# A change to a kernel

A Trainium2 kernel in Tile. Each change is traced through the code before it is run; then its result is given, and at the end why.

## The inputs

From the reference program:

~~~python
D_MODEL = 1024
BATCH = 1
SEQ = 256
DEPTH = 2
DEC_BATCH = 8
DEC_SEQ = 4
PAST_LEN = 2048
PAGE_SIZE = 128
N_MIXERS = 2
N_CONV_LAYERS = (DEPTH + 1) // 2
N_NSA_LAYERS = DEPTH // 2
D_FF = 2816
CONV_W = 3
N_HEADS = 16
HEAD_DIM = D_MODEL // N_HEADS
N_KV_HEADS = 4
GROUP = N_HEADS // N_KV_HEADS
KV_W = N_KV_HEADS * HEAD_DIM
NSA_IN = N_HEADS * HEAD_DIM + 6 * KV_W + 3 * N_HEADS
L_CMP = 32
L_SEL = 64
TOP_N = 16
WINDOW = 512
Q_CHUNK = 16
NORM_EPS = 1e-6
FORCE_BONUS = 1e4
NEG = -1e30
kernel_name = "conv_nsa_macaron_hybrid_step"
_drawn_inputs = setup_inputs
def setup_inputs(seed: int = 0) -> dict:
    key = jax.random.key(seed)
    ks = iter(jax.random.split(key, 32))
    n_pages = PAST_LEN // PAGE_SIZE
    n_used = DEC_BATCH * n_pages
    n_phys = (n_used * 5) // 4
    wb = min(WINDOW, PAST_LEN)
    def nrm(shape, scale):
        return jax.random.normal(next(ks), shape, jnp.float32) * scale
    def gain(shape):
        return 1.0 + nrm(shape, 0.02)
    page_table = jax.random.permutation(next(ks), n_phys)[:n_used].astype(jnp.int32).reshape(DEC_BATCH, n_pages)
    return {
        "x_prompt": nrm((BATCH, SEQ, D_MODEL), 1.0),
        "x_sample": nrm((DEC_BATCH, DEC_SEQ, D_MODEL), 1.0),
        "state_conv": nrm((N_CONV_LAYERS, DEC_BATCH, CONV_W - 1, D_MODEL), 1.0),
        "cache_cmp_kv": nrm((N_NSA_LAYERS, n_phys, PAGE_SIZE, 2, N_KV_HEADS, HEAD_DIM), 1.0),
        "cache_sel_kv": nrm((N_NSA_LAYERS, n_phys, PAGE_SIZE, 2, N_KV_HEADS, HEAD_DIM), 1.0),
        "cache_win_kv": nrm((N_NSA_LAYERS, DEC_BATCH, wb, 2, N_KV_HEADS, HEAD_DIM), 1.0),
        "page_table": page_table,
        "norm_ffa": gain((DEPTH, D_MODEL)),
        "w_ffa_gu": nrm((DEPTH, D_MODEL, 2 * D_FF), D_MODEL ** -0.5),
        "w_ffa_down": nrm((DEPTH, D_FF, D_MODEL), D_FF ** -0.5),
        "norm_mix": gain((DEPTH, D_MODEL)),
        "norm_ffb": gain((DEPTH, D_MODEL)),
        "w_ffb_gu": nrm((DEPTH, D_MODEL, 2 * D_FF), D_MODEL ** -0.5),
        "w_ffb_down": nrm((DEPTH, D_FF, D_MODEL), D_FF ** -0.5),
        "w_conv_in": nrm((N_CONV_LAYERS, D_MODEL, 3 * D_MODEL), D_MODEL ** -0.5),
        "w_conv": nrm((N_CONV_LAYERS, CONV_W, D_MODEL), CONV_W ** -0.5),
        "w_conv_out": nrm((N_CONV_LAYERS, D_MODEL, D_MODEL), D_MODEL ** -0.5),
        "w_nsa_in": nrm((N_NSA_LAYERS, D_MODEL, NSA_IN), D_MODEL ** -0.5),
        "pe_cmp": nrm((N_NSA_LAYERS, L_CMP, HEAD_DIM), 0.1),
        "w_cmp_k1": nrm((N_NSA_LAYERS, L_CMP, HEAD_DIM, HEAD_DIM), (L_CMP * HEAD_DIM) ** -0.5),
        "w_cmp_k2": nrm((N_NSA_LAYERS, HEAD_DIM, HEAD_DIM), HEAD_DIM ** -0.5),
        "w_cmp_v1": nrm((N_NSA_LAYERS, L_CMP, HEAD_DIM, HEAD_DIM), (L_CMP * HEAD_DIM) ** -0.5),
        "w_cmp_v2": nrm((N_NSA_LAYERS, HEAD_DIM, HEAD_DIM), HEAD_DIM ** -0.5),
        "w_nsa_out": nrm((N_NSA_LAYERS, N_HEADS * HEAD_DIM, D_MODEL), (N_HEADS * HEAD_DIM) ** -0.5),
        "norm_final": gain((D_MODEL,)),
    }
def setup_inputs(seed=0):
    import zlib
    import numpy as np
    out = dict(_drawn_inputs(seed))
    spreads = {}
    factors = {'cache_sel_kv': 2.949,
     'norm_ffa': 4.115,
     'norm_ffb': 7.029,
     'pe_cmp': 13.178,
     'norm_final': 8.112,
     'w_cmp_v1': 4.313,
     'w_cmp_v2': 3.862}
    for name, (base, spread) in spreads.items():
        noise = np.random.default_rng([zlib.crc32(name.encode()), seed]).standard_normal(out[name].shape)
        drawn = base * np.exp(spread * noise) if base else spread * noise
        out[name] = __import__('jax').numpy.asarray(drawn.astype(out[name].dtype))
    for name, factor in factors.items():
        out[name] = (out[name] * factor).astype(out[name].dtype)
    return out
~~~

## The kernel

This version passes the check below. Parts that the changes do not touch are left out, as marked.

~~~python
from contextlib import ExitStack, contextmanager
import concourse.bass as bass
import concourse.tile as tile
from concourse import mybir
from concourse._compat import with_exitstack
F32 = mybir.dt.float32
F32R = mybir.dt.float32r
I32 = mybir.dt.int32
AF = mybir.ActivationFunctionType
OP = mybir.AluOpType
AX = mybir.AxisListType
PSUM = bass.MemoryType.PSUM
P = 128
D = 1024
KD = D // P
FF = 2816
NF = FF // P
NP = 256
NB = 8
NT = 4
NS = NB * NT
N = NP + NS
KV = 4
HD = 64
PAGE = 128
NPG = 16
FILL = 0.19
EPS = 1e-6
NEG = -1e30
SCALE = HD ** -0.5
N_IN = 2608
UE = NP + 2 + NB * (NT + 2)
RAW, SPLIT, PAGES = 5, 4, 3
V_FFA, V_MIX, V_FFB, V_FIN, V_CONV, V_PE = 0, 16, 32, 48, 56, 80
class Weights:
    AHEAD = 2
    def __init__(self, nc, raw, split, bufs):
        self.nc, self.raw, self.split, self.bufs = nc, raw, split, bufs
        self.chunks, self.units = [], []
        self.loaded = self.done = self.used = 0
        self.live = 0
        self.left = {}
        self.tiles, self.parts = {}, {}
        self.stop = None
    def chunk(self, loads, nk, cols):
        self.chunks.append((loads, nk, cols))
        return len(self.chunks) - 1
    def unit(self, c, view):
        self.units.append((c, view))
        self.left[c] = self.left.get(c, 0) + 1
    def load_ahead(self):
        end = len(self.chunks) if self.stop is None else self.stop
        while self.loaded < end and self.live < self.bufs:
            loads, nk, cols = self.chunks[self.loaded]
            t = self.raw.tile([P, 2048], F32, name="raw")
            v = t[:, :nk * cols].rearrange("p (k c) -> p k c", c=cols)
            for put, src in loads:
                self.nc.sync.dma_start(put(v), src)
            self.tiles[self.loaded] = v
            self.loaded += 1
            self.live += 1
    def convert(self):
        c, view = self.units[self.done]
        v = view(self.tiles[c])
        hi, lo = [self.split.tile([P, 1024], F32R, name=n) for n in ("whi", "wlo")]
        n = 1
        for x in v.shape[1:]:
            n *= x
        parts = []
        for t in (hi, lo):
            t = t[:, :n]
            if len(v.shape) == 4:
                t = t.rearrange("p (k a c) -> p k a c", a=v.shape[2], c=v.shape[3])
            else:
                t = t.rearrange("p (k c) -> p k c", c=v.shape[2])
            parts.append(t)
        self.nc.scalar.activation(parts[0], v, AF.Copy)
        self.nc.vector.tensor_sub(parts[1], v, parts[0])
        nk = v.shape[1]
        self.parts[self.done] = [t[:, :n].rearrange("p (k c) -> p k c", k=nk) for t in (hi, lo)]
        self.done += 1
        self.left[c] -= 1
        if not self.left[c]:
            del self.tiles[c]
            self.live -= 1
            self.load_ahead()
    def ahead(self):
        self.load_ahead()
        while self.done < len(self.units) and self.done <= self.used + self.AHEAD:
            if self.units[self.done][0] not in self.tiles:
                break
            self.convert()
    def next(self):
        self.ahead()
        r = self.parts.pop(self.used)
        self.used += 1
        return r
@with_exitstack
def tile_step(ctx, tc, x_prompt, x_sample, state_conv, cache_cmp, cache_sel, cache_win, page_table,
              norm_ffa, w_ffa_gu, w_ffa_down, norm_mix, norm_ffb, w_ffb_gu, w_ffb_down,
              w_conv_in, w_conv, w_conv_out, w_nsa_in, pe_cmp, w_cmp_k1, w_cmp_k2, w_cmp_v1, w_cmp_v2,
              w_nsa_out, norm_final,
              y_prompt, y_sample, conv_p, conv_s, cmp_p, cmp_s, sel_p, sel_s, win_p, win_s):
    nc = tc.nc
    const = ctx.enter_context(tc.tile_pool(name="const", bufs=1))
    raw = ctx.enter_context(tc.tile_pool(name="raw", bufs=RAW))
    split = ctx.enter_context(tc.tile_pool(name="split", bufs=SPLIT))
    tmp = ctx.enter_context(tc.tile_pool(name="tmp", bufs=1))
    ctx.enter_context(tc.manual_schedule())
    banks = {}
    @contextmanager
    def psum_banks(**counts):
        with tc.tile_pool(name="psum", bufs=2, space=PSUM) as pool:
            banks.update(pool=pool, **counts)
            yield
    def bank(name):
        return banks["pool"].tile([P, 512], F32, name=name, bufs=banks[name])
    def mmb():
        return bank("mm")
    def trb():
        return bank("tr")
    def accb():
        return bank("acc")
    def mm(out, lhsT, rhs, start, stop):
        nc.tensor.matmul(out, lhsT, rhs, start=start, stop=stop, skip_group_check=True)
    vec = const.tile([96, P], F32, name="vec")
    xp_in = x_prompt.rearrange("b (a p) d -> p (b a) d", p=P)
    xs_in = x_sample.rearrange("b t d -> (b t) d")
    xnat = raw.tile([P, 2048], F32, name="raw")
    xv = xnat.rearrange("p (a d) -> p a d", a=2)
    xsn = raw.tile([P, 2048], F32, name="raw")
    nc.sync.dma_start(xv, xp_in)
    nc.scalar.dma_start(xsn[:NS, :D], xs_in)
    for off, ap in ((V_FFA, norm_ffa), (V_MIX, norm_mix), (V_FFB, norm_ffb), (V_CONV, w_conv[0])):
        n = ap.shape[0] * KD
        nc.scalar.dma_start(vec[off:off + n, :], ap.rearrange("l (k p) -> (l k) p", p=P))
    nc.scalar.dma_start(vec[V_FIN:V_FIN + KD, :], norm_final.rearrange("(k p) -> k p", p=P))
    nc.scalar.dma_start(vec[V_PE:V_PE + 16, :], pe_cmp[0].rearrange("(a b) d -> a (b d)", b=2))
    st_in = raw.tile([P, 2048], F32, name="raw")[:16, :D]
    nc.scalar.dma_start(st_in, state_conv[0].rearrange("b w d -> (b w) d"))
    ptb = const.tile([P, P], I32, name="ptb")
    nc.scalar.dma_start(ptb, bass.AP(tensor=page_table.tensor, offset=page_table.offset, ap=[[0, P], [1, P]]))
    mid = ctx.enter_context(tc.tile_pool(name="mid", bufs=1))
    W2 = const.tile([P, HD], F32, name="W2")
    jp = const.tile([P, P], I32, name="jp")
    nc.gpsimd.iota(jp, pattern=[[1, P]], base=0, channel_multiplier=-1)
    ident = const.tile([P, P], F32, name="ident")
    nc.vector.tensor_scalar(ident, jp, 0.0, None, op0=OP.is_equal)
    ones = const.tile([P, P], F32, name="ones")
    nc.vector.memset(ones, 1.0)
    eps = const.tile([P, 1], F32, name="eps")
    nc.vector.memset(eps, EPS)
    def tr(out, in_):
        k = in_.shape[0]
        nc.tensor.transpose(out, in_, ident[:k, :k])
    W = Weights(nc, raw, split, RAW - 1)
    def cols_of(w2d, cols):
        v = w2d.rearrange("(k p) c -> p k c", p=P)
        return [(lambda t: t, v[:, :, cols:cols + 256])]
    def half(h):
        return lambda v: v[:, :, h * P:(h + 1) * P]
    def plan_ffn(gu, down):
        for f0, f1 in HALVES:
            for f in range(f0, f1, 2):
                g = W.chunk(cols_of(gu, f * P), KD, 256)
                u = W.chunk(cols_of(gu, FF + f * P), KD, 256)
                for h in range(2):
                    W.unit(g, half(h))
                    W.unit(u, half(h))
            m = (f1 - f0) // 2
            dv = down.rearrange("(k p) c -> p k c", p=P)
            for d in range(0, KD, 2):
                cs = [W.chunk([(lambda t: t, dv[:, f0 + i * m:f0 + (i + 1) * m, d * P:d * P + 256])], m, 256)
                      for i in range(2)]
                for h in range(2):
                    for c in cs:
                        W.unit(c, half(h))
    HALVES = ((0, 12), (12, 22))
    def plan_conv():
        for d in range(0, KD, 2):
            for part in (1, 2, 0):
                c = W.chunk(cols_of(w_conv_in[0], part * D + d * P), KD, 256)
                for h in range(2):
                    W.unit(c, half(h))
        for d in range(0, KD, 2):
            c = W.chunk(cols_of(w_conv_out[0], d * P), KD, 256)
            for h in range(2):
                W.unit(c, half(h))
    plan_ffn(w_ffa_gu[0], w_ffa_down[0])
    plan_conv()
    plan_ffn(w_ffb_gu[0], w_ffb_down[0])
    plan_ffn(w_ffa_gu[1], w_ffa_down[1])
    def plan_nsa():
        v = w_nsa_in[0].rearrange("(k p) c -> p k c", p=P)
        for t in range(6):
            c = W.chunk([(lambda t: t, v[:, :, D + t * 256:D + (t + 1) * 256])], KD, 256)
            for h in range(2):
                W.unit(c, half(h))
        c = W.chunk([(lambda t: t, v[:, :, D + 6 * 256:N_IN])], KD, 48)
        W.unit(c, lambda v: v)
        for pr in range(2):
            for gp in range(2):
                loads = []
                for kp in range(2):
                    c0 = (2 * pr + kp) * 256 + gp * P
                    loads.append((lambda t, kp=kp: t[:, :, kp * P:(kp + 1) * P], v[:, :, c0:c0 + P]))
                c = W.chunk(loads, KD, 256)
                for gg in range(2):
                    W.unit(c, lambda v, gg=gg: v.rearrange("p k (kp x) -> p k kp x", kp=2)[:, :, :, gg * HD:(gg + 1) * HD])
        W.attention = len(W.chunks)
        o = w_nsa_out[0].rearrange("(pr kp g d) c -> kp d pr g c", pr=2, kp=2, d=HD)
        for d in range(0, KD, 2):
            loads = []
            for kp in range(2):
                for pr in range(2):
                    loads.append((lambda t, kp=kp, pr=pr: t[kp * HD:(kp + 1) * HD, pr * 4:(pr + 1) * 4],
                                  o[kp, :, pr, :, d * P:d * P + 256]))
            c = W.chunk(loads, KD, 256)
            for h in range(2):
                W.unit(c, half(h))
        W.stop = W.attention
    plan_nsa()
    plan_ffn(w_ffb_gu[1], w_ffb_down[1])
    xT = const.tile([P, KD, N], F32, name="xT")
    xh = const.tile([P, KD, N], F32R, name="xh")
    xl = const.tile([P, KD, N], F32R, name="xl")
    ss = const.tile([P, N], F32, name="ss")
    vecT = const.tile([P, 96], F32, name="vecT")
    sT = const.tile([P, KD, 16], F32, name="sT")
    def vectors():
        pv = trb()
        tr(pv[:, :96], vec)
        nc.vector.tensor_copy(vecT, pv[:, :96])
        ps = trb()
        for d in range(KD):
            tr(ps[:, d * 16:(d + 1) * 16], st_in[:, d * P:(d + 1) * P])
        nc.vector.tensor_copy(sT, ps[:, :KD * 16].rearrange("p (d s) -> p d s", d=KD))
    def gated(d, v):
        g = vecT[:, v + d:v + d + 1]
        nc.scalar.activation(xh[:, d], xT[:, d], AF.Copy, scale=g)
        nc.vector.scalar_tensor_tensor(xl[:, d], xT[:, d], g, xh[:, d], op0=OP.mult, op1=OP.subtract)
        sq = tmp.tile([P, N], F32, name="sq", bufs=2)
        nc.scalar.activation(sq, xT[:, d], AF.Square)
        if d == 0:
            nc.gpsimd.tensor_copy(ss, sq)
        else:
            nc.gpsimd.tensor_add(ss, ss, sq)
    def token_factor():
        p = accb()
        mm(p[:, :N], ones, ss, True, True)
        r = tmp.tile([P, N], F32, name="rms")
        nc.scalar.activation(r, p[:, :N], AF.Sqrt, scale=1.0 / D, bias=eps)
        rB = tmp.tile([P, N], F32, name="rB")
        nc.vector.reciprocal(rB, r)
        return rB
    def product(p, ah, al, k0, nk, start, stop):
        hi, lo = W.next()
        o = p[:hi.shape[2], :N]
        for k in range(nk):
            s, e = start and k == 0, stop and k == nk - 1
            mm(o, hi[:, k], ah[:, k0 + k], s, False)
            mm(o, hi[:, k], al[:, k0 + k], False, False)
            mm(o, lo[:, k], ah[:, k0 + k], False, e)
    def products2(p0, p1, ah, al, late=2, between=None):
        u = [W.next(), W.next()]
        for ks in (range(KD - late), range(KD - late, KD)):
            for p, (hi, lo) in zip((p0, p1), u):
                for k in ks:
                    mm(p[:, :N], hi[:, k], ah[:, k], k == 0, False)
                    mm(p[:, :N], hi[:, k], al[:, k], False, False)
                    mm(p[:, :N], lo[:, k], ah[:, k], False, k == KD - 1)
            if ks[0] == 0 and between:
                between()
    waiting = []
    def later(n, f):
        waiting.append([n, f])
    def tick(cost):
        due = [w for w in waiting if w[0] <= 1]
        waiting[:] = [w for w in waiting if w[0] > 1]
        for w in waiting:
            w[0] -= 1
        for _, f in due:
            f()
        fill.step(cost)
    def flush():
        while waiting:
            tick(0)
    class Fill:
        def __init__(self):
            self.gen, self.owed, self.rate = None, 0.0, 0.0
        def step(self, cost):
            self.owed += cost * self.rate
            while self.gen is not None and self.owed > 0:
                try:
                    self.owed -= next(self.gen)
                except StopIteration:
                    self.gen = None
        def drain(self):
            self.owed = 1e9
            self.step(0)
    fill = Fill()
    def pair(work, name, n):
        return (work.tile([P, n, N], F32R, name=name + "h", bufs=1), work.tile([P, n, N], F32R, name=name + "l", bufs=1))
    def ffn(work, v_next):
        Ah, Al = pair(work, "A", 12)
        rB = None
        for f0, f1 in HALVES:
            nf = f1 - f0
            for f in range(nf):
                pg, pu = mmb(), mmb()
                if f0 == 0 and f == 0:
                    products2(pg, pu, xh, xl)
                    rB = token_factor()
                else:
                    product(pg, xh, xl, 0, KD, True, True)
                    tick(3.0)
                    product(pu, xh, xl, 0, KD, True, True)
                tick(3.0)
                t1 = work.tile([P, N], F32, name="t1")
                nc.vector.tensor_mul(t1, pg[:, :N], rB)
                s1 = work.tile([P, N], F32, name="s1")
                nc.scalar.activation(s1, t1, AF.Silu)
                t2 = work.tile([P, N], F32, name="t2")
                nc.vector.tensor_mul(t2, pu[:, :N], rB)
                a = work.tile([P, N], F32, name="a")
                nc.gpsimd.tensor_mul(a, s1, t2)
                def rest(f=f, a=a):
                    nc.scalar.activation(Ah[:, f], a, AF.Copy)
                    nc.vector.tensor_sub(Al[:, f], a, Ah[:, f])
                later(1, rest)
            m = nf // 2
            for d in range(KD):
                py = mmb()
                product(py, Ah, Al, 0, m, True, False)
                tick(2.2)
                product(py, Ah, Al, m, m, False, True)
                nc.vector.scalar_tensor_tensor(xT[:, d], py[:, :N], 0.5, xT[:, d], op0=OP.mult, op1=OP.add)
                if f1 == NF:
                    gated(d, v_next)
                tick(2.2)
    def conv_mixer(work, v_next):
        Ah, Al = pair(work, "A", 12)
        ust = work.tile([P, KD, 18], F32, name="ust", bufs=1)
        rB = None
        vals = {}
        def state(d):
            ue = work.tile([P, UE], F32, name="ue")
# ... lines 348 to 350 left out
            nc.vector.tensor_copy(us[:, :, 0:2], sT[:, d].rearrange("p (b w) -> p b w", w=2))
            nc.gpsimd.tensor_mul(ue[:, 2:NP + 2], cg[:, :NP], v[:, :NP])
            nc.gpsimd.tensor_mul(us[:, :, 2:], cg[:, NP:].rearrange("p (b t) -> p b t", t=NT),
                                 v[:, NP:].rearrange("p (b t) -> p b t", t=NT))
            later(1, lambda: taps(d, ue, us))
        def taps(d, ue, us):
            nc.vector.tensor_copy(ust[:, d, 0:2], ue[:, NP:NP + 2])
            nc.vector.tensor_copy(ust[:, d, 2:].rearrange("p (b w) -> p b w", w=2), us[:, :, NT:])
            wc = [vecT[:, V_CONV + i * KD + d:V_CONV + i * KD + d + 1] for i in range(3)]
            c = work.tile([P, UE], F32, name="cv")
            n = UE - 2
            nc.scalar.activation(c[:, :n], ue[:, :n], AF.Copy, scale=wc[0])
            nc.vector.scalar_tensor_tensor(c[:, :n], ue[:, 1:n + 1], wc[1], c[:, :n], op0=OP.mult, op1=OP.add)
            nc.vector.scalar_tensor_tensor(c[:, :n], ue[:, 2:n + 2], wc[2], c[:, :n], op0=OP.mult, op1=OP.add)
            vals["c", d] = c
        def gate(d):
            bg, c = vals[0, d], vals["c", d]
            a = work.tile([P, N], F32, name="a")
            nc.gpsimd.tensor_mul(a[:, :NP], bg[:, :NP], c[:, :NP])
            nc.gpsimd.tensor_mul(a[:, NP:].rearrange("p (b t) -> p b t", t=NT),
                                 bg[:, NP:].rearrange("p (b t) -> p b t", t=NT),
                                 c[:, NP + 2:].rearrange("p (b w) -> p b w", w=NT + 2)[:, :, :NT])
            later(1, lambda: parts(d, a))
        def parts(d, a):
            nc.scalar.activation(Ah[:, d], a, AF.Copy)
            nc.vector.tensor_sub(Al[:, d], a, Ah[:, d])
        for d0 in range(0, KD, 2):
            for part in (1, 2, 0):
                ps = {d: mmb() for d in (d0, d0 + 1)}
                if d0 == 0 and part == 1:
                    products2(ps[0], ps[1], xh, xl)
                    rB = token_factor()
                for d, p in ps.items():
                    if not (d0 == 0 and part == 1):
                        product(p, xh, xl, 0, KD, True, True)
                    t = work.tile([P, N], F32, name=("t1", "t2", "s1")[part])
                    nc.vector.tensor_mul(t, p[:, :N], rB)
                    vals[part, d] = t
                    if part == 2:
                        state(d)
                    if part == 0:
                        later(1, lambda d=d: gate(d))
                    tick(3.0)
        p0, p1 = mmb(), mmb()
        tick(0)
        products2(p0, p1, Ah, Al, late=2, between=flush)
        for d in range(KD):
            if d < 2:
                p = (p0, p1)[d]
            else:
                p = mmb()
                product(p, Ah, Al, 0, KD, True, True)
            nc.vector.tensor_add(xT[:, d], p[:, :N], xT[:, d])
            gated(d, v_next)
            tick(3.0)
        so = raw.tile([P, 2048], F32, name="raw")[:18, :D]
        for hb in range(2):
            ps = trb()
            for i in range(4):
                tr(ps[:18, i * P:(i + 1) * P], ust[:, hb * 4 + i])
            nc.scalar.activation(so[:, hb * 512:(hb + 1) * 512], ps[:18], AF.Copy)
        nc.scalar.dma_start(conv_p[0, 0], so[0:2])
        nc.scalar.dma_start(conv_s[0].rearrange("b w d -> (b w) d"), so[2:18])
    def final_out(work):
        rB = token_factor()
        yo = [raw.tile([P, 2048], F32, name="raw").rearrange("p (a d) -> p a d", a=2) for _ in range(2)]
        for d in range(KD):
            y = work.tile([P, N], F32, name="t1")
            nc.vector.scalar_tensor_tensor(y, xT[:, d], vecT[:, V_FIN + d:V_FIN + d + 1], rB, op0=OP.mult, op1=OP.mult)
            ps = trb()
            tr(ps[:, 0:P], y[:, 0:P])
            tr(ps[:, P:2 * P], y[:, P:2 * P])
            tr(ps[:NS, 2 * P:3 * P], y[:, 2 * P:])
            nc.scalar.activation(yo[0][:, :, d * P:(d + 1) * P], ps[:, :2 * P].rearrange("p (a d) -> p a d", a=2), AF.Copy)
            nc.vector.tensor_copy(yo[1][:NS, 0, d * P:(d + 1) * P], ps[:NS, 2 * P:3 * P])
        nc.sync.dma_start(y_prompt[0].rearrange("(a p) d -> p a d", p=P), yo[0])
        nc.scalar.dma_start(y_sample.rearrange("b t d -> (b t) d"), yo[1][:NS, 0])
    KcT = mid.tile([P, 2, NB, 64], F32, name="KcT")
    Vc = mid.tile([P, NB, KV * HD], F32, name="Vc")
    b1 = const.tile([P, 1], F32, name="b1")
    idxc = const.tile([P, 64], I32, name="idxc")
    idxs = const.tile([P, 32], I32, name="idxs")
    rows_c = cache_cmp[0].rearrange("n (q l) c k d -> (n q) (l c k d)", l=2)
    rows_s = cache_sel[0].rearrange("n (q l) c k d -> (n q) (l c k d)", l=4)
    GELU = AF.Gelu_apprx_tanh
    def indices():
        pi = const.tile([P, 1], I32, name="pi")
        nc.gpsimd.iota(pi, pattern=[[0, 1]], base=0, channel_multiplier=1)
        for step, idx, pages in ((64, idxc, 2), (32, idxs, 4)):
            for q in range(pages):
                sl = slice(q * step, (q + 1) * step)
                off = const.tile([P, 1], F32, name=f"off{step}")
                nc.vector.tensor_scalar(off[sl], pi[sl], float(-q * step), None, op0=OP.add)
                nc.vector.tensor_scalar(idx[sl], ptb[sl, q::pages], float(step), off[sl], op0=OP.mult, op1=OP.add)
    def gelu_hidden(H, w, pool):
        Hs = pool.tile([P, P], F32, name="Hs")
        nc.scalar.activation(Hs[:, :w], H[:, :w], GELU, bias=b1)
        return Hs
    def load_w1(pool):
        w = pool.tile([P, 16, P], F32, name="W1", bufs=1)
        for c, src in enumerate((w_cmp_k1, w_cmp_v1)):
            nc.scalar.dma_start(w[:, :, c * 64:(c + 1) * 64], src[0].rearrange("(a b) d e -> (b d) a e", b=2))
        return w
    def cmp_side(cw):
        W1 = load_w1(cw)
        nc.scalar.dma_start(W2[0:64], w_cmp_k2[0])
        nc.scalar.dma_start(W2[64:], w_cmp_v2[0])
        tiles = {}
        def load(i):
            if i < 64:
                tiles[i] = cw.tile([P, 1024], F32, name="rc", bufs=3)
                nc.gpsimd.indirect_dma_start(out=tiles[i], out_offset=None, in_=rows_c,
                                             in_offset=bass.IndirectOffsetOnAxis(ap=idxc[:, i:i + 1], axis=0))
        for i in range(2):
            load(i)
        yield 3.0
        pb = accb()
        for lp in range(16):
            mm(pb[:, 0:1], W1[:, lp], vecT[:, V_PE + lp:V_PE + lp + 1], lp == 0, lp == 15)
        nc.vector.tensor_copy(b1, pb[:, 0:1])
        yield 3.4
        for b in range(NB):
            for h in range(2):
                XT = [cw.tile([P, 2048], F32, name=f"xt{c}", bufs=1) for c in range(2)]
                for j in range(4):
                    i = b * 8 + h * 4 + j
                    load(i + 2)
                    t = cw.tile([P, 1024], F32, name="rd", bufs=2)
                    nc.scalar.activation(t.rearrange("p (x l d) -> p x l d", x=8, l=2),
                                         tiles.pop(i).rearrange("p (l x d) -> p x l d", x=8, l=2), AF.Copy)
                    for c in range(2):
                        ps = trb()
                        for kv in range(KV):
                            o = (c * KV + kv) * P
                            tr(ps[:, kv * P:(kv + 1) * P], t[:, o:o + P])
                        o = XT[c].rearrange("p (l k n) -> p k n l", l=16, k=KV)[:, :, j * 8:(j + 1) * 8]
                        v = ps.rearrange("p (k n l) -> p k n l", k=KV, n=8)
                        if c == 0:
                            nc.scalar.activation(o, v, AF.Copy)
                        else:
                            nc.vector.tensor_copy(o, v)
                        yield 0.55
                H = accb()
                for lp in range(16):
                    for c in range(2):
                        mm(H[c * 64:(c + 1) * 64, :P], W1[:, lp, c * 64:(c + 1) * 64],
                           XT[c][:, lp * P:(lp + 1) * P], lp == 0, lp == 15)
                    if lp % 2:
                        yield 0.54
                Hs = gelu_hidden(H, P, cw)
                yield 0.1
                z = accb()
                for kp in range(2):
                    mm(z[kp * 64:(kp + 1) * 64, 0:64], W2[0:64],
                       Hs[0:64].rearrange("e (pr kp n) -> e kp pr n", pr=2, kp=2)[:, kp], True, True)
                hs = slice(h * 32, (h + 1) * 32)
                for kv in range(KV):
                    mm(z[hs, 64 + kv * 64:128 + kv * 64], Hs[64:, kv * 32:(kv + 1) * 32], W2[64:], True, True)
                nc.vector.tensor_copy(KcT[:, :, b, hs], z[:, 0:64].rearrange("p (a n) -> p a n", a=2))
                nc.scalar.activation(Vc[hs, b], z[hs, 64:320], AF.Copy)
                yield 0.6
    def nsa(at, v_next):
        scope = [at]
        def A(name, shape, dt=F32):
            return at.tile(shape, dt, name=name, bufs=1)
        def T(name, shape, dt=F32, bufs=1):
            return scope[-1].tile(shape, dt, name=name, bufs=bufs)
        def big(n, name):
            return split.tile([P, 1024], F32R, name=name).bitcast(F32)[:, :n]
        enter = ExitStack()
        enter.enter_context(psum_banks(mm=4, tr=2, acc=2))
        tin = enter.enter_context(tc.tile_pool(name="tin", bufs=2))
# ... lines 523 to 539 left out
        def c_rows():
            for j, (sh, m) in enumerate(((6, 1), (5, 1), (4, 1), (2, 3), (0, 3), (2, 31), (3, 15))):
                ts(rI[:, j + 1:j + 2], rI[:, 0:1], sh, m, op0=OP.logical_shift_right, op1=OP.bitwise_and)
            nc.vector.tensor_copy(rF[:, 0:8], rI)
        def c_cols():
            stt(col["kv"], col["pr"], 2.0, col["kp"], op0=OP.mult, op1=OP.add)
            stt(col["kvg"], col["kv"], 4.0, col["g"], op0=OP.mult, op1=OP.add)
            stt(col["csel"], col["b2"], 4.0, col["t"], op0=OP.mult, op1=OP.add)
            stt(col["csel"], col["g"], 8.0, col["csel"], op0=OP.mult, op1=OP.add)
            stt(col["csel"], col["pr"], 32.0, col["csel"], op0=OP.mult, op1=OP.add)
            nc.vector.tensor_copy(lin, fI)
        def c_prompt():
            ts(vmask, lin[:, :16], col["r8"], None, op0=OP.is_equal)
            ts(f2, fI, 7, None, op0=OP.bitwise_and)
            ts(rep, f2[:8], col["p"][:8], None, op0=OP.is_equal)
            ts(cm01, cmI, 0.0, None, op0=OP.is_le)
            ts(cmN, cm01, -1.0, -NEG, op0=OP.add, op1=OP.mult)
            ts(cm[:, P:], jp, 0.0, NEG, op0=OP.is_gt, op1=OP.mult)
        def c_four():
            ts(f2, fI, 2, None, op0=OP.logical_shift_right)
            nc.vector.tensor_copy(four, f2)
            ts(G, four, col["r4"], None, op0=OP.is_equal)
            ts(Sel, lin[:, :64], col["csel"], None, op0=OP.is_equal)
            ts(okvg, lin[:, :16], col["kvg"], None, op0=OP.is_equal)
            ts(okp, lin[:, :2], col["kp"], None, op0=OP.is_equal)
        def c_tokens():
            ts(f2, f2, 3, None, op0=OP.bitwise_and)
            nc.vector.tensor_copy(tk, f2)
            ts(lin, lin, 64.0, None, op0=OP.is_ge)
            stt(tk, lin, 4.0, tk, op0=OP.mult, op1=OP.add)
            for i in range(4):
                ts(pm[:NS, i:i + 1], col["p"][:NS], float(-8 * i), None, op0=OP.add)
                ts(toksel[:, i], tk[:NS], pm[:NS, i:i + 1], None, op0=OP.is_equal)
        def c_new():
            ts(f2[:, :NS], fI[:, :NS], 3, None, op0=OP.bitwise_and)
            ts(tl, f2[:, :NS], col["t"], None, op0=OP.is_le)
            for i in range(4):
                ts(pm[:, i:i + 1], col["b2"], float(2 * i), None, op0=OP.add)
                stt(nm[:, i], four[:, :NS], pm[:, i:i + 1], tl, op0=OP.is_equal, op1=OP.mult)
            ts(nm, nm, -1.0, -NEG, op0=OP.add, op1=OP.mult)
            for j in range(4):
                ts(wm[:, j, 0:1], col["t"], float(j), NEG, op0=OP.is_ge, op1=OP.mult)
# ... lines 582 to 588 left out
        R, V = {}, {}
        RS = A("RS", [P, 512])
# ... lines 591 to 594 left out
        VcP = T("VcP", [8, KV * HD])
        def rows(t, src):
            dst, dst_s, pb = outs[t]
            R[t] = T("Rk", [P, 2, 256])
# ... lines 599 to 622 left out
        XP = [T(f"XP{c}", [P, 16, KV, 8]) for c in range(2)]
# ... lines 624 to 636 left out
        def cmp_prompt():
            H = accb()
            for lp in range(16):
                for c in range(2):
                    mm(H[c * 64:(c + 1) * 64, :32], W1[:, lp, c * 64:(c + 1) * 64],
                       XP[c][:, lp].rearrange("p k n -> p (k n)"), lp == 0, lp == 15)
            Hs = gelu_hidden(H, 32, at)
            later(1, lambda: cmp_prompt2(Hs))
# ... lines 645 to 656 left out
        def cmp_prompt3():
            z = accb()
            mm(z[:, :256], rep, VcP, True, True)
            for pr in range(2):
                nc.vector.tensor_tensor(
                    VcBig[:, pr * 4:(pr + 1) * 4].rearrange("p g (a d) -> p g a d", a=2),
                    z[:, pr * P:(pr + 1) * P].rearrange("p (a d) -> p a d", a=2)[:, None].to_broadcast([P, 4, 2, HD]),
                    vmask[:, pr * 8:(pr + 1) * 8].rearrange("p (g a) -> p g a", a=2)[:, :, :, None].to_broadcast([P, 4, 2, HD]),
                    op=OP.mult)
        rB = None
# ... lines 667 to 698 left out
        def gates():
            ps = trb()
            for a in range(2):
                tr(ps[:, a * 48:(a + 1) * 48], gt[:, a * P:(a + 1) * P])
            tr(ps[:NS, 96:144], gt[:, NP:])
            nc.vector.tensor_copy(gN, ps[:, :96].rearrange("p (a c) -> p a c", a=2))
            nc.vector.tensor_copy(gS, ps[:NS, 96:144])
            later(1, gates2)
        def gates2():
            ps = trb()
            for i in range(4):
                mm(ps[:, i * 48:(i + 1) * 48], toksel[:, i], gS, True, True)
            gm = T("gm", [P, 12, 16])
            nc.vector.tensor_tensor(gm, ps[:, :192].rearrange("p (a c) -> p a c", c=16),
                                    okvg[:, None, :].to_broadcast([P, 12, 16]), op=OP.mult)
            nc.vector.tensor_reduce(grow.rearrange("p a b -> p (a b)"), gm, AX.X, OP.add)
# ... lines 715 to 728 left out
        enter.enter_context(psum_banks(mm=3, tr=3, acc=2))
        scope[-1] = enter.enter_context(tc.tile_pool(name="att", bufs=2))
        Oh, Ol = xh, xl
        K = {1: kT[2], 2: kT[4]}
# ... lines 733 to 755 left out
        def prompt_cmp2(s):
            ps = trb()
            for a in range(2):
                tr(ps[:, a * P:(a + 1) * P], s[:, a].rearrange("p h n -> p (h n)"))
            nc.vector.tensor_copy(PcT, ps[:, :NP])
# ... lines 761 to 793 left out
        def prompt_turn(u):
            S1, S0, mx, sm = units[u]
            PA = big(4 * NP, ("wlo", "whi")[u % 2]).rearrange("p (j k) -> p j k", j=4)
            PB = T("PB", [P, 4, P])
# ... lines 798 to 807 left out
        def prompt_values(u):
            pr, g = divmod(u, 4)
            PA, PB = units.pop(u)
# ... lines 811 to 823 left out
        def load_pages():
            while len(pages) + len(done) < len(order):
# ... lines 826 to 831 left out
                t = raw.tile([P, 2048], F32, name="raw") if ring == "raw" else T("page", [P, 2048], F32, PAGES)
# ... lines 833 to 841 left out
        def groups():
            return [(b2 * 2 + pr, b2, pr) for b2 in range(2) for pr in range(2)]
# ... lines 844 to 860 left out
        def s_imp(i):
            M, L, nb, Og, s = stats[i]
            rc = T("rc", [P, 1], F32, 2)
            nc.vector.reciprocal(rc, L[:, 0:1])
            pc = T("pcs", [P, 64])
            ts(pc, s[:, 0:64], rc, None, op0=OP.mult)
            masks[i] = pc
# ... lines 868 to 882 left out
        def s_mask(i):
            rk = T("rk", [P, 30])
            nc.vector.tensor_reduce(rk, masks[i], AX.X, OP.add)
            mk = T("mk", [P, 32, 16], F32, 2)
            nc.gpsimd.memset(mk[:, 0:32:31], 0.0)
            ts(mk[:, 1:31], rk[:, :, None].to_broadcast([P, 30, 16]), 12.5, NEG, op0=OP.is_ge, op1=OP.mult)
            masks[i] = mk
# ... lines 890 to 906 left out
        def s_scores(c):
# ... lines 908 to 915 left out
            S = T("S", [P, 4, P], F32, 2)
# ... lines 917 to 924 left out
        def s_turn_p(c):
            pt = trb()
            S = SS.pop(c)
            for s in range(4):
                tr(pt[:, s * P:(s + 1) * P], S[:, s])
            PTs[c] = T("PTs", [P, 4, P], F32, 2)
            nc.vector.tensor_copy(PTs[c], pt.rearrange("p (s r) -> p s r", s=4))
# ... lines 932 to 972 left out
        def s_final2(i):
            s, a = stats[i]
            pt = trb()
            tr(pt[:, :P], s)
            PTm = T("PTm", [P, P], F32, 2)
            nc.vector.tensor_copy(PTm, pt[:, :P])
            stats[i] = (PTm, a)
        def s_final3(i):
            PTm, a = stats[i]
            o = accb()
            for q, b2, pr in groups():
                mm(o[q * 32:(q + 1) * 32, :P], PTm[:, q * 32:(q + 1) * 32], Vc[:, 2 * i + b2, pr * P:(pr + 1) * P], True, True)
            nc.vector.tensor_add(a, o[:, :P], a)
            av = a.rearrange("p (k d) -> p k d", k=2)
            nc.vector.tensor_tensor(av, av, okp[:, :, None].to_broadcast([P, 2, HD]), op=OP.mult)
        def s_out(i):
            a = stats.pop(i)[1]
            o = accb()
            mm(o[:, :64], a, Sel, True, True)
            v = o[:, :64].rearrange("p (u x) -> p u x", u=KD)
            cs = slice(NP + 8 * i, NP + 8 * (i + 1))
            nc.scalar.activation(Oh[:, :, cs], v, AF.Copy)
            nc.vector.tensor_sub(Ol[:, :, cs], v, Oh[:, :, cs])
# ... lines 996 to 1005 left out
        def hook(r, f, *a):
            at_round.setdefault(r, []).append((f, a))
# ... lines 1008 to 1019 left out
        NC = len(chunks)
        def item():
            if prompt:
                prompt.pop(0)()
        load_pages()
        nc.scalar.activation(Vc[64:], RS[64:, None, 256:].to_broadcast([64, NB, 256]), AF.Copy)
        s_small(0)
        s = prompt_cmp()
# ... lines 1028 to 1037 left out
        for c in range(NC + 3):
# ... lines 1039 to 1053 left out
            if c < NC:
                s_values(c)
        while prompt:
            item()
        W.stop = None
        enter.close()
        enter.enter_context(psum_banks(mm=4, tr=2, acc=2))
        p0, p1 = mmb(), mmb()
        products2(p0, p1, Oh, Ol)
        for d in range(KD):
            if d < 2:
                p = (p0, p1)[d]
            else:
                p = mmb()
                product(p, Oh, Ol, 0, KD, True, True)
            nc.vector.tensor_add(xT[:, d], p[:, :N], xT[:, d])
            tick(3.0)
        for d in range(KD):
            gated(d, v_next)
        enter.close()
    with psum_banks(mm=4, tr=2, acc=2), tc.tile_pool(name="ffn0", bufs=2) as work:
        vectors()
        for d in range(KD):
            ps = mmb()
            tr(ps[:, 0:P], xv[:, 0, d * P:(d + 1) * P])
            tr(ps[:, P:2 * P], xv[:, 1, d * P:(d + 1) * P])
            tr(ps[:, 2 * P:N], xsn[:NS, d * P:(d + 1) * P])
            nc.vector.tensor_copy(xT[:, d], ps[:, :N])
            gated(d, V_FFA)
        indices()
        fill.gen = cmp_side(work)
        fill.rate = FILL
        ffn(work, V_MIX)
        conv_mixer(work, V_FFB)
        ffn(work, V_FFA + KD)
        ffn(work, V_MIX + KD)
        fill.drain()
    with tc.tile_pool(name="nsa", bufs=2) as at:
        nsa(at, V_FFB + KD)
    with psum_banks(mm=4, tr=2, acc=2), tc.tile_pool(name="ffn1", bufs=2) as work:
        ffn(work, V_FIN)
        final_out(work)
_INS = ["x_prompt", "x_sample", "state_conv", "cache_cmp_kv", "cache_sel_kv", "cache_win_kv", "page_table",
        "norm_ffa", "w_ffa_gu", "w_ffa_down", "norm_mix", "norm_ffb", "w_ffb_gu", "w_ffb_down",
        "w_conv_in", "w_conv", "w_conv_out", "w_nsa_in", "pe_cmp", "w_cmp_k1", "w_cmp_k2", "w_cmp_v1",
        "w_cmp_v2", "w_nsa_out", "norm_final"]
_OUTS = [(1, 256, 1024), (8, 4, 1024), (1, 1, 2, 1024), (1, 8, 2, 1024),
         (1, 1, 256, 2, 4, 64), (1, 8, 4, 2, 4, 64), (1, 1, 256, 2, 4, 64), (1, 8, 4, 2, 4, 64),
         (1, 1, 256, 2, 4, 64), (1, 8, 512, 2, 4, 64)]
def kernel(**inputs):
    import numpy as np
    import concourse.bacc as bacc
    from concourse.bass_utils import run_bass_kernel_spmd
    nc = bacc.Bacc("TRN2", target_bir_lowering=False, num_devices=1)
    arrays, args = {}, []
    for name in _INS:
        a = np.ascontiguousarray(inputs[name])
        arrays[f"in_{name}_dram"] = a
        args.append(nc.dram_tensor(f"in_{name}_dram", a.shape, mybir.dt.from_np(a.dtype), kind="ExternalInput").ap())
    for i, shape in enumerate(_OUTS):
        args.append(nc.dram_tensor(f"out_{i}_dram", shape, F32, kind="ExternalOutput").ap())
    with tile.TileContext(nc) as tc:
        tile_step(tc, *args)
    r = run_bass_kernel_spmd(nc, [arrays], core_ids=[0])
    return tuple(r.results[0][f"out_{i}_dram"] for i in range(len(_OUTS)))
~~~

## The check

Each version is built for the chip and then run in the instruction-level simulator with its race detector on. The run must end, and the outputs must be finite and agree with the reference within bounds. A version can fail by a data race, a semaphore race, a deadlock, NaN or inf, wrong values, a read of memory that it has not written, or a refusal by the build. The simulator fills memory that was never written with NaN and refuses most reads of bytes that still belong to an earlier tile. Tile gives a tile its slot at its first write; tiles of one tag take their slots in the order in which the code first writes them, while other ready work may be reordered; a deadlock over slots is found when the kernel is built. The race detector takes semaphore waits and drains, with what follows from them, as order. Queue order serves between TensorE's matmuls and transposes, except in the row-tile case below; on another engine it does not order a compute instruction's write after an earlier compute instruction's read, whatever the distance. It also counts as data races, when nothing orders them, two engines on one PSUM bank and 32-partition quadrant, reads included; two matmuls from different row tiles of one tiling mode into one bank and quadrant; and two Pool instructions in which different Q7 cores both read or both write the same 16 partitions, the cores being counted from each operand's start partition. A wait on an engine's compute instruction covers its earlier compute instructions. Most reads of SBUF or PSUM bytes last written under another tensor's name are refused, padding included.

## Change 1, to the kernel above

~~~diff
--- before.py
+++ after.py
@@ -24,14 +24,14 @@
 HD = 64
 PAGE = 128
 NPG = 16
-FILL = 0.19
+FILL = 0.235
 EPS = 1e-6
 NEG = -1e30
 SCALE = HD ** -0.5
 N_IN = 2608
 UE = NP + 2 + NB * (NT + 2)
 RAW, SPLIT, PAGES = 5, 4, 3
-V_FFA, V_MIX, V_FFB, V_FIN, V_CONV, V_PE = 0, 16, 32, 48, 56, 80
+V_FFA, V_PE, V_MIX, V_FFB, V_FIN, V_CONV = 0, 16, 32, 48, 64, 72
 class Weights:
     AHEAD = 2
     def __init__(self, nc, raw, split, bufs):
@@ -48,9 +48,9 @@
     def unit(self, c, view):
         self.units.append((c, view))
         self.left[c] = self.left.get(c, 0) + 1
-    def load_ahead(self):
+    def load_ahead(self, most=99):
         end = len(self.chunks) if self.stop is None else self.stop
-        while self.loaded < end and self.live < self.bufs:
+        while self.loaded < end and self.live < min(self.bufs, most):
             loads, nk, cols = self.chunks[self.loaded]
             t = self.raw.tile([P, 2048], F32, name="raw")
             v = t[:, :nk * cols].rearrange("p (k c) -> p k c", c=cols)
@@ -123,25 +123,28 @@
         return bank("acc")
     def mm(out, lhsT, rhs, start, stop):
         nc.tensor.matmul(out, lhsT, rhs, start=start, stop=stop, skip_group_check=True)
+    mid = ctx.enter_context(tc.tile_pool(name="mid", bufs=1))
     vec = const.tile([96, P], F32, name="vec")
-    xp_in = x_prompt.rearrange("b (a p) d -> p (b a) d", p=P)
-    xs_in = x_sample.rearrange("b t d -> (b t) d")
     xnat = raw.tile([P, 2048], F32, name="raw")
     xv = xnat.rearrange("p (a d) -> p a d", a=2)
     xsn = raw.tile([P, 2048], F32, name="raw")
-    nc.sync.dma_start(xv, xp_in)
-    nc.scalar.dma_start(xsn[:NS, :D], xs_in)
-    for off, ap in ((V_FFA, norm_ffa), (V_MIX, norm_mix), (V_FFB, norm_ffb), (V_CONV, w_conv[0])):
+    st_in = raw.tile([P, 2048], F32, name="raw")[:16, :D]
+    ptb = const.tile([P, P], I32, name="ptb")
+    W2 = const.tile([P, HD], F32, name="W2")
+    def load_vec(queue, off, ap):
         n = ap.shape[0] * KD
-        nc.scalar.dma_start(vec[off:off + n, :], ap.rearrange("l (k p) -> (l k) p", p=P))
-    nc.scalar.dma_start(vec[V_FIN:V_FIN + KD, :], norm_final.rearrange("(k p) -> k p", p=P))
-    nc.scalar.dma_start(vec[V_PE:V_PE + 16, :], pe_cmp[0].rearrange("(a b) d -> a (b d)", b=2))
-    st_in = raw.tile([P, 2048], F32, name="raw")[:16, :D]
-    nc.scalar.dma_start(st_in, state_conv[0].rearrange("b w d -> (b w) d"))
-    ptb = const.tile([P, P], I32, name="ptb")
-    nc.scalar.dma_start(ptb, bass.AP(tensor=page_table.tensor, offset=page_table.offset, ap=[[0, P], [1, P]]))
-    mid = ctx.enter_context(tc.tile_pool(name="mid", bufs=1))
-    W2 = const.tile([P, HD], F32, name="W2")
+        queue.dma_start(vec[off:off + n, :], ap.rearrange("l (k p) -> (l k) p", p=P))
+    load_vec(nc.scalar, V_FFA, norm_ffa)
+    nc.sync.dma_start(xv, x_prompt.rearrange("b (a p) d -> p (b a) d", p=P))
+    nc.scalar.dma_start(xsn[:NS, :D], x_sample.rearrange("b t d -> (b t) d"))
+    def load_rest():
+        q = nc.gpsimd
+        for off, ap in ((V_MIX, norm_mix), (V_FFB, norm_ffb), (V_CONV, w_conv[0])):
+            load_vec(q, off, ap)
+        q.dma_start(vec[V_FIN:V_FIN + KD, :], norm_final.rearrange("(k p) -> k p", p=P))
+        q.dma_start(vec[V_PE:V_PE + 16, :], pe_cmp[0].rearrange("(a b) d -> a (b d)", b=2))
+        q.dma_start(st_in, state_conv[0].rearrange("b w d -> (b w) d"))
+        q.dma_start(ptb, bass.AP(tensor=page_table.tensor, offset=page_table.offset, ap=[[0, P], [1, P]]))
     jp = const.tile([P, P], I32, name="jp")
     nc.gpsimd.iota(jp, pattern=[[1, P]], base=0, channel_multiplier=-1)
     ident = const.tile([P, P], F32, name="ident")
@@ -154,17 +157,20 @@
         k = in_.shape[0]
         nc.tensor.transpose(out, in_, ident[:k, :k])
     W = Weights(nc, raw, split, RAW - 1)
-    def cols_of(w2d, cols):
+    def cols_of(w2d, cols, w=256):
         v = w2d.rearrange("(k p) c -> p k c", p=P)
-        return [(lambda t: t, v[:, :, cols:cols + 256])]
+        return [(lambda t: t, v[:, :, cols:cols + w])]
     def half(h):
         return lambda v: v[:, :, h * P:(h + 1) * P]
-    def plan_ffn(gu, down):
+    def plan_ffn(gu, down, first=False):
         for f0, f1 in HALVES:
-            for f in range(f0, f1, 2):
-                g = W.chunk(cols_of(gu, f * P), KD, 256)
-                u = W.chunk(cols_of(gu, FF + f * P), KD, 256)
-                for h in range(2):
+            cuts = list(range(f0, f1, 2)) + [f1]
+            if first and not f0:
+                cuts = [f0] + list(range(f0 + 1, f1, 2)) + [f1]
+            for f, e in zip(cuts, cuts[1:]):
+                g = W.chunk(cols_of(gu, f * P, (e - f) * P), KD, (e - f) * P)
+                u = W.chunk(cols_of(gu, FF + f * P, (e - f) * P), KD, (e - f) * P)
+                for h in range(e - f):
                     W.unit(g, half(h))
                     W.unit(u, half(h))
             m = (f1 - f0) // 2
@@ -186,7 +192,7 @@
             c = W.chunk(cols_of(w_conv_out[0], d * P), KD, 256)
             for h in range(2):
                 W.unit(c, half(h))
-    plan_ffn(w_ffa_gu[0], w_ffa_down[0])
+    plan_ffn(w_ffa_gu[0], w_ffa_down[0], first=True)
     plan_conv()
     plan_ffn(w_ffb_gu[0], w_ffb_down[0])
     plan_ffn(w_ffa_gu[1], w_ffa_down[1])
@@ -227,24 +233,30 @@
     ss = const.tile([P, N], F32, name="ss")
     vecT = const.tile([P, 96], F32, name="vecT")
     sT = const.tile([P, KD, 16], F32, name="sT")
-    def vectors():
+    def vectors(r0, r1):
         pv = trb()
-        tr(pv[:, :96], vec)
-        nc.vector.tensor_copy(vecT, pv[:, :96])
+        tr(pv[:, :r1], vec[:r1])
+        nc.vector.tensor_copy(vecT[:, r0:r1], pv[:, r0:r1])
+    def states():
         ps = trb()
         for d in range(KD):
             tr(ps[:, d * 16:(d + 1) * 16], st_in[:, d * P:(d + 1) * P])
         nc.vector.tensor_copy(sT, ps[:, :KD * 16].rearrange("p (d s) -> p d s", d=KD))
-    def gated(d, v):
-        g = vecT[:, v + d:v + d + 1]
-        nc.scalar.activation(xh[:, d], xT[:, d], AF.Copy, scale=g)
-        nc.vector.scalar_tensor_tensor(xl[:, d], xT[:, d], g, xh[:, d], op0=OP.mult, op1=OP.subtract)
+    def gated_hi(d, v):
+        nc.scalar.activation(xh[:, d], xT[:, d], AF.Copy, scale=vecT[:, v + d:v + d + 1])
+    def gated_lo(d, v):
+        nc.vector.scalar_tensor_tensor(xl[:, d], xT[:, d], vecT[:, v + d:v + d + 1], xh[:, d], op0=OP.mult, op1=OP.subtract)
+    def squares(d):
         sq = tmp.tile([P, N], F32, name="sq", bufs=2)
         nc.scalar.activation(sq, xT[:, d], AF.Square)
         if d == 0:
             nc.gpsimd.tensor_copy(ss, sq)
         else:
             nc.gpsimd.tensor_add(ss, ss, sq)
+    def gated(d, v):
+        gated_hi(d, v)
+        gated_lo(d, v)
+        squares(d)
     def token_factor():
         p = accb()
         mm(p[:, :N], ones, ss, True, True)
@@ -301,7 +313,7 @@
     fill = Fill()
     def pair(work, name, n):
         return (work.tile([P, n, N], F32R, name=name + "h", bufs=1), work.tile([P, n, N], F32R, name=name + "l", bufs=1))
-    def ffn(work, v_next):
+    def ffn(work, after):
         Ah, Al = pair(work, "A", 12)
         rB = None
         for f0, f1 in HALVES:
@@ -336,7 +348,7 @@
                 product(py, Ah, Al, m, m, False, True)
                 nc.vector.scalar_tensor_tensor(xT[:, d], py[:, :N], 0.5, xT[:, d], op0=OP.mult, op1=OP.add)
                 if f1 == NF:
-                    gated(d, v_next)
+                    after(d)
                 tick(2.2)
     def conv_mixer(work, v_next):
         Ah, Al = pair(work, "A", 12)
@@ -411,20 +423,43 @@
             nc.scalar.activation(so[:, hb * 512:(hb + 1) * 512], ps[:18], AF.Copy)
         nc.scalar.dma_start(conv_p[0, 0], so[0:2])
         nc.scalar.dma_start(conv_s[0].rearrange("b w d -> (b w) d"), so[2:18])
+    fin = {}
+    def last(work, d):
+        y = work.tile([P, N], F32, name="t1")
+        nc.scalar.activation(y, xT[:, d], AF.Copy, scale=vecT[:, V_FIN + d:V_FIN + d + 1])
+        squares(d)
+        h, i = divmod(d, 4)
+        if i == 0:
+            fin[h] = [trb(), trb(), accb()]
+        for a in range(3):
+            tr(fin[h][a][:min(P, N - a * P), i * P:(i + 1) * P], y[:, a * P:min(N, (a + 1) * P)])
+        if d == 0:
+            fin["y"] = [raw.tile([P, 2048], F32, name="raw").rearrange("p (a d) -> p a d", a=2) for _ in range(2)]
+        if d == 3:
+            Y, Z = fin["y"]
+            nc.scalar.activation(Y[:, 0, :512], fin[0][0], AF.Copy)
+            nc.vector.tensor_copy(Y[:, 1, :512], fin[0][1])
+            nc.vector.tensor_copy(Z[:NS, 0, :512], fin[0][2][:NS])
     def final_out(work):
-        rB = token_factor()
-        yo = [raw.tile([P, 2048], F32, name="raw").rearrange("p (a d) -> p a d", a=2) for _ in range(2)]
-        for d in range(KD):
-            y = work.tile([P, N], F32, name="t1")
-            nc.vector.scalar_tensor_tensor(y, xT[:, d], vecT[:, V_FIN + d:V_FIN + d + 1], rB, op0=OP.mult, op1=OP.mult)
-            ps = trb()
-            tr(ps[:, 0:P], y[:, 0:P])
-            tr(ps[:, P:2 * P], y[:, P:2 * P])
-            tr(ps[:NS, 2 * P:3 * P], y[:, 2 * P:])
-            nc.scalar.activation(yo[0][:, :, d * P:(d + 1) * P], ps[:, :2 * P].rearrange("p (a d) -> p a d", a=2), AF.Copy)
-            nc.vector.tensor_copy(yo[1][:NS, 0, d * P:(d + 1) * P], ps[:NS, 2 * P:3 * P])
-        nc.sync.dma_start(y_prompt[0].rearrange("(a p) d -> p a d", p=P), yo[0])
-        nc.scalar.dma_start(y_sample.rearrange("b t d -> (b t) d"), yo[1][:NS, 0])
+        Y, Z = fin["y"]
+        p = accb()
+        for a in range(3):
+            m = min(P, N - a * P)
+            mm(p[:m, a:a + 1], ss[:, a * P:a * P + m], ones[:, 0:1], True, True)
+        r = tmp.tile([P, 4], F32, name="rn")
+        for rows, cs in ((slice(0, P), slice(0, 2)), (slice(0, NS), slice(2, 3))):
+            nc.scalar.activation(r[rows, cs], p[rows, cs], AF.Sqrt, scale=1.0 / D, bias=eps[rows])
+            nc.vector.reciprocal(r[rows, cs], r[rows, cs])
+        nc.scalar.activation(Y[:, 0, 512:], fin[1][0], AF.Copy, scale=r[:, 0:1])
+        nc.vector.tensor_scalar(Y[:, 0, :512], Y[:, 0, :512], r[:, 0:1], None, op0=OP.mult)
+        yv = y_prompt[0].rearrange("(a p) d -> p a d", p=P)
+        nc.sync.dma_start(yv[:, 0], Y[:, 0])
+        nc.vector.tensor_scalar(Y[:, 1, 512:], fin[1][1], r[:, 1:2], None, op0=OP.mult)
+        nc.scalar.activation(Y[:, 1, :512], Y[:, 1, :512], AF.Copy, scale=r[:, 1:2])
+        nc.sync.dma_start(yv[:, 1], Y[:, 1])
+        nc.scalar.activation(Z[:NS, 0, 512:], fin[1][2][:NS], AF.Copy, scale=r[:NS, 2:3])
+        nc.vector.tensor_scalar(Z[:NS, 0, :512], Z[:NS, 0, :512], r[:NS, 2:3], None, op0=OP.mult)
+        nc.scalar.dma_start(y_sample.rearrange("b t d -> (b t) d"), Z[:NS, 0])
     KcT = mid.tile([P, 2, NB, 64], F32, name="KcT")
     Vc = mid.tile([P, NB, KV * HD], F32, name="Vc")
     b1 = const.tile([P, 1], F32, name="b1")
@@ -452,6 +487,11 @@
             nc.scalar.dma_start(w[:, :, c * 64:(c + 1) * 64], src[0].rearrange("(a b) d e -> (b d) a e", b=2))
         return w
     def cmp_side(cw):
+        yield 3.0
+        vectors(V_PE, 96)
+        states()
+        indices()
+        yield 3.0
         W1 = load_w1(cw)
         nc.scalar.dma_start(W2[0:64], w_cmp_k2[0])
         nc.scalar.dma_start(W2[64:], w_cmp_v2[0])
@@ -1071,27 +1111,37 @@
         for d in range(KD):
             gated(d, v_next)
         enter.close()
+    def to(v):
+        return lambda d: gated(d, v)
     with psum_banks(mm=4, tr=2, acc=2), tc.tile_pool(name="ffn0", bufs=2) as work:
-        vectors()
+        W.load_ahead(3)
+        vectors(0, V_PE)
+        for d in range(KD + 1):
+            if d < KD:
+                ps = mmb()
+                tr(ps[:, 0:P], xv[:, 0, d * P:(d + 1) * P])
+                tr(ps[:, P:2 * P], xv[:, 1, d * P:(d + 1) * P])
+                tr(ps[:, 2 * P:N], xsn[:NS, d * P:(d + 1) * P])
+                nc.vector.tensor_copy(xT[:, d], ps[:, :N])
+                gated_hi(d, V_FFA)
+            if d:
+                gated_lo(d - 1, V_FFA)
+            if d in (2, 5):
+                W.convert()
         for d in range(KD):
-            ps = mmb()
-            tr(ps[:, 0:P], xv[:, 0, d * P:(d + 1) * P])
-            tr(ps[:, P:2 * P], xv[:, 1, d * P:(d + 1) * P])
-            tr(ps[:, 2 * P:N], xsn[:NS, d * P:(d + 1) * P])
-            nc.vector.tensor_copy(xT[:, d], ps[:, :N])
-            gated(d, V_FFA)
-        indices()
+            squares(d)
+        load_rest()
         fill.gen = cmp_side(work)
         fill.rate = FILL
-        ffn(work, V_MIX)
+        ffn(work, to(V_MIX))
         conv_mixer(work, V_FFB)
-        ffn(work, V_FFA + KD)
-        ffn(work, V_MIX + KD)
+        ffn(work, to(V_FFA + KD))
+        ffn(work, to(V_MIX + KD))
         fill.drain()
     with tc.tile_pool(name="nsa", bufs=2) as at:
         nsa(at, V_FFB + KD)
     with psum_banks(mm=4, tr=2, acc=2), tc.tile_pool(name="ffn1", bufs=2) as work:
-        ffn(work, V_FIN)
+        ffn(work, lambda d: last(work, d))
         final_out(work)
 _INS = ["x_prompt", "x_sample", "state_conv", "cache_cmp_kv", "cache_sel_kv", "cache_win_kv", "page_table",
         "norm_ffa", "w_ffa_gu", "w_ffa_down", "norm_mix", "norm_ffb", "w_ffb_gu", "w_ffb_down",
~~~

### Trace

1. The hunks, in order.
 - `FILL` goes from 0.19 to 0.235. The `vec` row offsets move.
 - `load_ahead` gains `most`.
 - `mid` opens earlier. Most start loads move to the Pool queue in `load_rest`, so the first write of `st_in` (tag "raw") comes later.
 - `cols_of` and `plan_ffn` get 128-wide chunks for the first half of the first FFN.
 - `vectors` splits into two calls plus `states`. `gated` splits into three functions.
 - `ffn` takes a callback.
 - `last` and `final_out` transpose the unnormalised result and scale it afterwards. They use tags "tr", "acc", "t1", "rn" and two "raw" tiles.
 - `cmp_side` takes over `vectors(V_PE, 96)`, `states` and `indices`.
 - The main block preloads three chunks and converts two units during the input transposes.

2. Do the `vec` offsets overlap? FFA 0-15, PE 16-31, MIX 32-47, FFB 48-63, FIN 64-71, CONV 72-95. That makes 96 rows, each written once. `vectors(0, V_PE)` reads `vec[:16]`, which `load_vec(nc.scalar, V_FFA, norm_ffa)` wrote. The later call transposes all 96 rows and copies columns 16 to 95. This closes.

3. Is `vecT` at V_MIX written before its first read? The first tick gives 3.0 x 0.235 = 0.705 and runs the generator to its first `yield 3.0`, leaving -2.295. Four further ticks of 3.0 make owed positive, and `vectors`, `states` and `indices` are emitted. The first V_MIX read is in the second half's down pass, dozens of ticks later. `ptb` and `st_in` are written in `load_rest`, before `fill.gen` is set. This closes.

4. Are the first chunks right? The cuts are 0, 1, 3, 5, 7, 9, 11, 12. Chunk 0 is g with 128 columns, chunk 1 is u with 128, chunk 2 is g with 256, and the last pair is again 128 wide. `half(0)` of a 128-wide view takes all of it. Units still alternate g, u for each f, as `ffn` consumes them. The two `convert` calls make units 0 and 1; the first `next` adds unit 2. Split slots number four for each name. Shapes hold.

5. Raw slots at the start: five. `xnat` and `xsn` take two, and `load_ahead(3)` takes three for c0, c1, c2. `convert` at d=2 finishes c0, so live is 2, and the unlimited `load_ahead()` loads c3 and c4. c3 can take c0's slot. c4 must wait for c1 (converted at d=5) or for `xnat` and `xsn` (last read by the d=7 transposes).
 That waiting DMA sits on SP. The conversion is on ScalarE and VectorE and the transposes are on TensorE, and their inputs c0 and c1 are already queued ahead of c4 on SP. So engine queues alone form no cycle here, although a slot is requested ahead of its release in the code.
 At d=5, c5 is loaded, leaving c2 to c5 live. `st_in` then takes the fifth slot after the x tiles go. Later weight loads keep at most four live. No cycle is shown.

6. `gated_lo(d - 1)` follows `gated_hi(d)`: at d=8 only `gated_lo(7)` runs. `squares` for 0 to 7 come afterwards and before `token_factor`. `ss` is begun by `tensor_copy` at d=0. This closes.

7. PSUM in `last`. At d=0, `fin[0]` takes both "tr" banks and one "acc" bank. d=0..3 fill columns 0 to 511, and for a=2 only rows 0:32. At d=4, `fin[1]` needs the tr banks again. They are released by `nc.scalar.activation(Y[:, 0, :512], fin[0][0], AF.Copy)` and the VectorE copy of `fin[0][1]`, so those evacuations must run. `fin[1][2]` takes the second acc bank. `p` in `final_out` takes the acc bank freed by the Z copy. The bank plan works if the Y and Z copies can proceed.

8. Can they proceed? Y and Z are "raw" tiles. The `tile()` calls stand at d=0, but the first writes are at d=3, so the slots are taken there. The weights then alive are those of the last FFN's second down pass: m=5, eight chunks, called c0 to c7, two for each d pair, with units in the order c0, c1, c0, c1.
 - d=0 uses units 0,1; d=1 uses 2,3; d=2 uses 4,5; d=3 uses 6,7.
 - `next` for unit u converts through u+2, from `self.done <= self.used + self.AHEAD`.
 - Unit 6 (second half of c2) is converted at `next(4)` and unit 7 (second half of c3) at `next(5)`. With these freed, `load_ahead` has loaded c6 and c7, since live may reach `RAW - 1` = 4.
 - `next(6)` and `next(7)` convert units 8 and 9, the first halves of c4 and c5.
 At `after(3)`, c4, c5, c6 and c7 are all live: four slots. Y takes the fifth. Z has none.

9. When does a slot come free for Z? c4 needs unit 10, its second half, which is converted at `next(8)`, in d=4. That conversion has `nc.scalar.activation(parts[0], v, AF.Copy)` and `nc.vector.tensor_sub(parts[1], v, parts[0])`. The subtraction reads c4 on VectorE, later in the code than `nc.vector.tensor_copy(Z[:NS, 0, :512], fin[0][2][:NS])`, also on VectorE. c5, c6 and c7 are released by still later subtractions. Y is held until its output DMA at the end.
 So the Z copy waits for a slot whose last reader stands behind it on the same in-order engine. That is a closed cycle if code order per engine is kept.

10. Could another order escape? The kernel enters `tc.manual_schedule()` and places its work by hand with `later` and `tick`, which points to code order. If the scheduler instead lets the ready unit-10 subtraction pass the blocked Z copy, c4 frees and Z proceeds, since unit 10 does not need Z. The Trainium skill states the VectorE queue as strict FIFO, so nothing overtakes once issued; only the builder's order could avoid the cycle.
 The old `final_out` first wrote its two raw tiles after every weight was converted. The conv mixer's single `so` fits the one slot left by `RAW - 1`. Two tiles beside four live weights is new.

11. Remaining numerics. `mm(p[:m, a:a + 1], ss[...], ones[:, 0:1])` gives each token's sum on its own partition. Sqrt and reciprocal touch columns 0:2 on 128 rows and column 2 on 32 rows, matching what was written. Each half of Y and Z is scaled exactly once. Operands are SBUF or PSUM on ScalarE and VectorE only. Values would be right.

12. Ranking. Offsets, chunk shapes, PSUM banks and values close. The raw tag is over-subscribed at d=3 of the final down pass: c4 to c7, Y and Z against five slots, with the release behind the waiter on VectorE. The forecast is a deadlock over slots found at build. The doubt left is whether the builder moves the ready subtraction ahead.

Verdict before the run: it deadlocks (chance of passing: 20 in 100).

### Result

The version deadlocked.

~~~text
DeadlockException: Deadlock detected!
Tile raw_15858 (needed by I-16009, InstTensorCopy from kernel.py::442) is waiting for a slot of tag 'raw' (without tag= or offset=, a tile's tag is its name) of pool 'raw' (bufs=5); all of that tag's slots are held by raw_15805, raw_15828, raw_15857, raw_15912, raw_15933.
If the tiles on a line above must be live at the same time, raise bufs= for their tag or give some of them another tag.
  line 1165, in kernel: with tile.TileContext(nc) as tc:
~~~

## Trying a fix

Step 8 found it: raw_15858 is Z, I-16009 its copy at line 442; the adjacent number raw_15857 is Y, and raw_15805, raw_15828, raw_15912, raw_15933 are c4 to c7. The repair tried here gives Z storage outside the five slots of tag 'raw'.

~~~diff
--- before.py
+++ after.py
@@ -435,5 +435,6 @@
             tr(fin[h][a][:min(P, N - a * P), i * P:(i + 1) * P], y[:, a * P:min(N, (a + 1) * P)])
         if d == 0:
-            fin["y"] = [raw.tile([P, 2048], F32, name="raw").rearrange("p (a d) -> p a d", a=2) for _ in range(2)]
+            fin["y"] = [raw.tile([P, 2048], F32, name="raw").rearrange("p (a d) -> p a d", a=2),
+                        work.tile([P, 1, D], F32, name="yz", bufs=1)]
         if d == 3:
             Y, Z = fin["y"]
~~~

Y keeps the fifth raw slot beside c4 to c7, and Z no longer waits for a weight. The new tag costs 4 KiB per partition in pool ffn1, which lacks the W1, rc, rd and xt tiles that ffn0 holds, so it should fit. Z's indexing and written range stay the same. The PSUM banks then free in order. The remaining risk is a race or value fault that the build failure hid. Chance of passing: 86 in 100.

The patched version passed the check.

The run confirms that moving `Z` alone out of tag 'raw' closes the deadlock for the check, and that nothing else in the change fails it; the patched version was not run on a chip. The patch cures the fault and adds no order. It gives up 4 KiB per partition in pool ffn1. `Y` still takes the one slot that the four live weights leave, so another "raw" tile there would bring the fault back.

## Why change 1 failed

The deciding rule comes from the check's text: a tile gets its slot at its first write, so the `tile()` calls at `d == 0` reserve nothing. Under `tc.manual_schedule()` the release of c4 stays behind the waiting Z copy. Before the change `final_out` also used two "raw" tiles, but wrote them only after every unit was converted, when no weight was left to hold a slot.

On a chip. The build stops while the instructions are being ordered, so no program exists and nothing reaches a chip.

The trace in hindsight. Steps 8 and 9 decided it, and both hold. Recounted against `self.done <= self.used + self.AHEAD`, units 8, 9 and 10 are converted at `next(6)`, `next(7)` and `next(8)`, as stated.

The result settles the doubt of step 10: the builder did not move the ready subtraction ahead of the blocked copy. That step's reading of the schedule was inference until the run. The start-up slots of step 5 bring no deadlock in the patched version, which leaves them as they were.

To carry over. When output tiles share a tag with prefetched weights and their first write moves into the loop that still consumes those weights, count live chunks plus new tiles at that write. If they exceed the tag's slots, check whether the next release depends on the waiting instruction: by standing behind it on the same engine where code order is kept, as here under `tc.manual_schedule()`, or through a chain of waits across engines.
